# A change to a kernel

A Trainium2 kernel in raw Bass. Each change is traced through the code before it is run; then its result is given, and at the end why.

## The inputs

From the reference program:

~~~python
D_MODEL = 1024
BATCH = 1
SEQ = 256
DEPTH = 1
DEC_BATCH = 1
DEC_SEQ = 2048
PAST_LEN = 128
ATT_HEADS = 8
KV_HEADS = 2
HEAD_DIM = 64
GQA_GROUP = ATT_HEADS // KV_HEADS
ATT_W = ATT_HEADS * HEAD_DIM
WINDOW = 128
BLOCK = 128
N_BUCKETS = 32
MAX_DIST = 128
HY_CH = D_MODEL - ATT_W
SHORT_K = 3
FILTER_HIDDEN = 64
N_BANDS = 16
POS_DIM = 1 + 2 * N_BANDS
FAST_DECAY_PCT = 0.3
SLOW_DECAY_PCT = 1.5
DECAY_TARGET = 1e-2
IN_W = 3 * HY_CH + (ATT_HEADS + 2 * KV_HEADS) * HEAD_DIM
D_FF = -(-8 * D_MODEL // (3 * 256)) * 256
EPS = 1e-6
kernel_name = "hymba_style_hyena_window_gqa_encoder"
_drawn_inputs = setup_inputs
def setup_inputs(seed: int = 0) -> dict:
    key = jax.random.key(seed)
    ks = jax.random.split(key, 24)
    nrm = lambda k, shape, s: jax.random.normal(k, shape, jnp.float32) * s
    return {
        "x_prompt": nrm(ks[0], (BATCH, SEQ, D_MODEL), 1.0),
        "x_sample": nrm(ks[1], (DEC_BATCH, DEC_SEQ, D_MODEL), 1.0),
        "norm1": 1.0 + nrm(ks[2], (DEPTH, D_MODEL), 0.02),
        "w_in": nrm(ks[3], (DEPTH, D_MODEL, IN_W), D_MODEL ** -0.5),
        "conv_w": nrm(ks[4], (DEPTH, SHORT_K, 3 * HY_CH), SHORT_K ** -0.5),
        "conv_b": nrm(ks[5], (DEPTH, 3 * HY_CH), 0.02),
        "f_w1": nrm(ks[6], (DEPTH, POS_DIM, FILTER_HIDDEN), POS_DIM ** -0.5),
        "f_b1": nrm(ks[7], (DEPTH, FILTER_HIDDEN), 0.02),
        "f_freq": 1.0 + nrm(ks[8], (DEPTH, FILTER_HIDDEN), 0.02),
        "f_w2": nrm(ks[9], (DEPTH, FILTER_HIDDEN, FILTER_HIDDEN), FILTER_HIDDEN ** -0.5),
        "f_b2": nrm(ks[10], (DEPTH, FILTER_HIDDEN), 0.02),
        "f_w3": nrm(ks[11], (DEPTH, FILTER_HIDDEN, 2 * HY_CH), FILTER_HIDDEN ** -0.5),
        "hy_skip": nrm(ks[12], (DEPTH, HY_CH), 1.0),
        "q_gain": 1.0 + nrm(ks[13], (DEPTH, HEAD_DIM), 0.02),
        "k_gain": 1.0 + nrm(ks[14], (DEPTH, HEAD_DIM), 0.02),
        "sink": nrm(ks[15], (DEPTH, ATT_HEADS), 0.5),
        "rel_bias": nrm(ks[16], (N_BUCKETS, ATT_HEADS), 0.5),
        "hy_gain": 1.0 + nrm(ks[17], (DEPTH, HY_CH), 0.02),
        "at_gain": 1.0 + nrm(ks[18], (DEPTH, ATT_W), 0.02),
        "w_out": nrm(ks[19], (DEPTH, D_MODEL, D_MODEL), D_MODEL ** -0.5),
        "norm2": 1.0 + nrm(ks[20], (DEPTH, D_MODEL), 0.02),
        "w_gate_up": nrm(ks[21], (DEPTH, D_MODEL, 2 * D_FF), D_MODEL ** -0.5),
        "w_down": nrm(ks[22], (DEPTH, D_FF, D_MODEL), D_FF ** -0.5),
    }
def setup_inputs(seed=0):
    import zlib
    import numpy as np
    out = dict(_drawn_inputs(seed))
    spreads = {}
    factors = {'conv_b': 3.008,
     'f_b1': 3.137,
     'f_freq': 5.406,
     'f_b2': 2.736,
     'q_gain': 5.386,
     'k_gain': 5.625,
     'sink': 8.0,
     'hy_gain': 5.013,
     'at_gain': 5.449,
     'norm2': 5.226}
    for name, (base, spread) in spreads.items():
        noise = np.random.default_rng([zlib.crc32(name.encode()), seed]).standard_normal(out[name].shape)
        drawn = base * np.exp(spread * noise) if base else spread * noise
        out[name] = __import__('jax').numpy.asarray(drawn.astype(out[name].dtype))
    for name, factor in factors.items():
        out[name] = (out[name] * factor).astype(out[name].dtype)
    return out
~~~

## The kernel

This version passes the check below. Parts that the changes do not touch are left out, as marked.

~~~python
import math
from contextlib import ExitStack
import concourse.bass as bass
from concourse import mybir
P = 128
D = 1024
KT = D // P
LS, LP = 2048, 256
T = LS + LP
NTT = T // P
CH = 384
NCH = T // CH
HY = 512
CT = HY // P
HEADS, KVH, HD = 8, 2, 64
FF = 2816
# ... lines 17 to 27 left out
SB0 = 16512
# ... lines 29 to 61 left out
def triple(pe, out, still, moving, start, stop):
    pe.matmul(out, still[0], moving[0], start=start, stop=False)
    pe.matmul(out, still[0], moving[1], start=False, stop=False)
    return pe.matmul(out, still[1], moving[0], start=False, stop=stop)
# ... lines 66 to 89 left out
def front(nc, ctx, early, x, w_in, norm1, conv, gains, block_ones, ident_in, z, f_w1, f_w2, f_w3, f_cols, skip, decay, fwd, inv, p_fwd, p_inv, dft16,
          rel_bias, onehot, flip, row_dram, u_rows, y_rows, x0_dram, qk_dram, k2_dram, v2_dram, f_dram, kp_dram, k_dram, a_dram, z_dram):
    NG, ROUNDS = 3, 6
    GT = NTT // NG
    WD = GT * P + 4
# ... lines 95 to 140 left out
    def oc_free(engine, m):
        if m >= 2:
            g, at = (m - 2) // 10, (m - 2) % 10
# ... lines 144 to 218 left out
    xhi = pr.sb("xhi", [P, KT, WD], F32R)
    xlo = pr.sb("xlo", [P, KT, WD], F32R)
    raw = pr.sb("raw", [P, 2, KT, P])
    whi = pr.sb("whi", [P, 2, KT, P], F32R)
    wlo = pr.sb("wlo", [P, 2, KT, P], F32R)
# ... lines 224 to 267 left out
    uhi = ur.sb("uhi", [P, 2, HY], F32R)
    ulo = ur.sb("ulo", [P, 2, HY], F32R)
# ... lines 270 to 318 left out
    raw_in, w_high, w_low = r.sems("raw_in", 2), r.sem("w_high"), r.sem("w_low")
# ... lines 320 to 419 left out
    def sync(sp):
        def bring_x(n):
            if n >= 5:
                sp.wait_ge(x_turned, 2 * last_turn(n - 5) + 2)
            t = n % NTT
            sp.dma_start(xs[:, n % 5, :], x[t * P:(t + 1) * P, :]).then_inc(x_in[n % 5], 16)
        def bring_w(n):
            if n >= 2:
                sp.wait_ge(w_low, n - 1)
            pieces = columns(n)
            if len(pieces) == 1:
                col = pieces[0][0]
                for k in (0, 4):
                    sp.dma_start(raw[:, n % 2, k:k + 4, :], w_in[:, k:k + 4, col:col + P]).then_inc(raw_in[n % 2], 16)
            for col, size, to in pieces if len(pieces) > 1 else ():
                sp.dma_start(raw[:, n % 2, :, to:to + size], w_in[:, :, col:col + size]).then_inc(raw_in[n % 2], 16)
# ... lines 436 to 584 left out
    def gpsimd(pool):
# ... lines 586 to 590 left out
        def wave(half, layer):
            if half == 0:
                if layer == 0:
                    pool.wait_ge(f_consts, 16 * 7)
                    pool.tensor_tensor(w3[0:64, 0, :], w3in[0:64, 0, :], w3in[0:64, 1, :], ALU.add).then_inc(w3_sum, 1)
                    pool.tensor_tensor(w3[0:64, 1, :], w3in[0:64, 0, :], w3in[0:64, 1, :], ALU.subtract).then_inc(w3_sum, 1)
# ... lines 597 to 604 left out
            pool.tensor_scalar(w, a, 0.15915494309189535, ROUNDER, ALU.mult, ALU.add).then_inc(wrapped[1], 1)
            pool.wait_ge(wrapped[1], n + 1)
            pool.tensor_scalar(w, w, -ROUNDER, None, ALU.add).then_inc(wrapped[1], 1)
        def wave_mid(half, layer):
# ... lines 609 to 611 left out
            part = feat[0:64, NTT // 2:NTT, :].rearrange("p a b -> p (a b)")
            pool.wait_ge(wrapped[1], n + 2)
            pool.tensor_scalar(part, w, -TWO_PI_HI, None, ALU.mult).then_inc(wrapped[1], 1)
            pool.wait_ge(wrapped[1], n + 3)
            pool.tensor_tensor(a, part, a, ALU.add).then_inc(wrapped[1], 1)
            pool.wait_ge(wrapped[1], n + 4)
            pool.tensor_scalar(part, w, -TWO_PI_LO, None, ALU.mult).then_inc(wrapped[1], 1)
            pool.wait_ge(wrapped[1], n + 5)
            pool.tensor_tensor(a, part, a, ALU.add).then_inc(wrapped[1], 1)
# ... lines 621 to 676 left out
        def product_step(j):
# ... lines 678 to 683 left out
            pool.tensor_tensor(yf[:, 0, :], pa[:, 0, :], pb[:, 1, :], ALU.subtract).then_inc(y_summed, 1)
            pool.tensor_tensor(yf[:, 1, :], pa[:, 1, :], pb[:, 0, :], ALU.add).then_inc(y_summed, 1)
# ... lines 686 to 724 left out
    def tensor(pe):
# ... lines 726 to 780 left out
        def first_half(rd, i, c):
# ... lines 782 to 786 left out
            if c == 0:
                pe.wait_ge(w_low, first_unit(rd) + i + 1)
# ... lines 789 to 858 left out
        def u_step(t):
# ... lines 860 to 864 left out
            for c in range(2):
# ... lines 866 to 868 left out
                triple(pe, gen[:, 2 * (t % 2) + c, :], (ut[:, t % 2, 0, o], ut[:, t % 2, 1, o]), (uhi[:, t % 2], ulo[:, t % 2]), True, True).then_inc(u_spectral, 1)
# ... lines 870 to 936 left out
    def scalar(act):
# ... lines 938 to 946 left out
        def weights(n):
# ... lines 948 to 950 left out
            act.copy(whi[:, n % 2], raw[:, n % 2]).then_inc(w_high, 1)
        def turn(rd, j):
            q = turn_number(rd, j)
            if rd and j < 2:
                act.wait_ge(unit_done, 2 * first_unit(rd) - 1)
                if j == 0 and rd != NG:
                    act.copy(xhi[:, :, 0:1], xhi[:, :, GT * P:GT * P + 1].bitcast(F32)).then_inc(edge_high, 1)
            elif rd:
                act.wait_ge(unit_done, 2 * first_unit(rd))
            for h in range(2):
                act.wait_ge(x_turned, 2 * q + h + 1)
                got = turned[:, h, :].rearrange("p (k c) -> p k c", k=4)
                if j == GT:
                    act.copy(xhi[:, 4 * h:4 * h + 4, GT * P + 1:GT * P + 2], got[:, :, 0:1]).then_inc(x_high, 1)
                else:
                    act.copy(xhi[:, 4 * h:4 * h + 4, place(rd, j):place(rd, j) + P], got).then_inc(x_high, 1)
        def u_turn(e):
            was = v_event(e - 3)
            if was is not None:
# ... lines 970 to 972 left out
                act.copy(kvst[:, 0, :], turned[:, c, 0:CH]).then_inc(v_high, 1)
# ... lines 974 to 979 left out
            act.copy(ust[:, m % 2], turned[:, m % 2, 0:CH].rearrange("p (j c) -> p j c", j=3)).then_inc(u_copied, 1)
# ... lines 981 to 985 left out
        def evict(rd, i, c):
# ... lines 987 to 1028 left out
            if i == 7:
# ... lines 1030 to 1036 left out
                act.copy(kvst[:, 0, :], oc[:, c, :]).then_inc(k_high, 1)
        def wave(half, layer):
            if half == 0 and layer == 0:
                act.wait_ge(w3_sum, 4)
                act.copy(w3hi[:], w3[:]).then_inc(w3_high, 1)
        def wave_end(half, layer):
# ... lines 1043 to 1053 left out
            act.copy(feat[64:128, t, 0:1], feat[0:64, t, 0:1]).then_inc(feat_first, 1)
# ... lines 1055 to 1057 left out
        def feature_high(t):
            if t >= 2:
                act.wait_ge(made, t - 1)
            act.copy(fhi[:, t % 2, :], feat[:, t, :]).then_inc(f_high, 1)
        def part_out(w):
# ... lines 1063 to 1065 left out
            act.copy(out[:, w % 2, 0, :], gen[:, 2, :]).then_inc(copied_a, 1)
        def made_step(t):
            if t:
# ... lines 1069 to 1071 left out
                act.copy(hhi[:, (t - 1) % 2], h[:]).then_inc(h_high, 1)
# ... lines 1073 to 1081 left out
        def eighth_high(n):
# ... lines 1083 to 1086 left out
            act.copy(sahi[:, n // 2 % 2, o], sa[:, n // 2 % 2, o]).then_inc(a_high, 1)
# ... lines 1088 to 1090 left out
        def eighth(t, c):
# ... lines 1092 to 1098 left out
            act.copy(sout[:, t % 2, 0, :], gen[:, 2 * (t % 2), :]).then_inc(out_a, 1)
        def u_part(t):
# ... lines 1101 to 1103 left out
            act.copy(uhi[:, t % 2], us[:, t % 2]).then_inc(u_high, 1)
        def first_u():
            u_part(0)
        def u_step(t):
# ... lines 1108 to 1113 left out
            act.copy(uo[:, t % 2, 0, :], gen[:, 2 * (t % 2), :]).then_inc(uo_re, 1)
        def octet_high(t):
# ... lines 1116 to 1118 left out
            act.copy(ahi[:, t % 2], ha[:, t % 2]).then_inc(ha_high, 1)
        def y_part(j):
# ... lines 1121 to 1126 left out
            act.copy(yhi[:, j % 2], yf[:]).then_inc(y_high, 1)
# ... lines 1128 to 1132 left out
        def return_step(j):
            if j == NJ - 2:
                y_part(NJ - 1)
            if j >= 1:
                o = j - 1
                for c in range(2):
# ... lines 1139 to 1141 left out
                    act.copy(zo[:, o % 2, c, :], gen[:, 2 + c, :]).then_inc(z_copied, 1)
        def z_part(t):
# ... lines 1144 to 1146 left out
            act.copy(zhi[:, t % 2], iz[:, t % 2]).then_inc(z_high, 1)
        def first_z():
            z_part(0)
        def z_step(t):
# ... lines 1151 to 1155 left out
            act.copy(rows[:, t % 2, :], gen[:, t % 2, :]).then_inc(rows_copied, 1)
# ... lines 1157 to 1163 left out
    def vector(dve):
# ... lines 1165 to 1171 left out
        def weights(n):
            dve.wait_ge(w_high, n + 1)
            dve.tensor_tensor(wlo[:, n % 2], raw[:, n % 2], whi[:, n % 2].bitcast(F32), ALU.subtract).then_inc(w_low, 1)
        def turn(rd, j):
            q = turn_number(rd, j)
            if rd and j == 0:
                dve.wait_ge(unit_done, 2 * first_unit(rd) - 1)
                if rd == NG:
                    dve.memset(xhi[:, :, 0:1].bitcast(F32), 0.0).then_inc(edge_low, 1)
                    dve.memset(xlo[:, :, 0:1].bitcast(F32), 0.0).then_inc(edge_low, 1)
                else:
                    dve.tensor_copy(xlo[:, :, 0:1], xlo[:, :, GT * P:GT * P + 1].bitcast(F32)).then_inc(edge_low, 1)
            if not peeks(rd) and j == 2:
                dve.wait_ge(unit_done, 2 * first_unit(rd))
                dve.memset(xhi[:, :, 4 * P + 1:4 * P + 2].bitcast(F32), 0.0).then_inc(edge_low, 1)
                dve.memset(xlo[:, :, 4 * P + 1:4 * P + 2].bitcast(F32), 0.0).then_inc(edge_low, 1)
            for h in range(2):
# ... lines 1189 to 1194 left out
                dve.tensor_tensor(xlo[:, 4 * h:4 * h + 4, o], got, xhi[:, 4 * h:4 * h + 4, o].bitcast(F32), ALU.subtract).then_inc(x_low, 1)
# ... lines 1196 to 1204 left out
        def evict(rd, i, c):
            if is_hyena(rd, i):
                j = hyena_number(rd, i, c)
                n = CH + 2 if split_chunk(rd, c) else CH
                typ, k, at = (i % 2, i // 2, i % 2) if rd < NG else (2, x0_tile(i), x0_tile(i) % 2)
                w, to = cw[:, typ, k, :], cx[:, at, c, 0:n]
                dve.wait_ge(centred, j + 1)
                dve.scalar_tensor_tensor(to, acc[:, c, 0:n], w[:, 0:1], to, ALU.mult, ALU.add).then_inc(tapped, 1)
                dve.wait_ge(tapped, j + 1)
                dve.scalar_tensor_tensor(to, acc[:, c, 2:2 + n], w[:, 2:3], to, ALU.mult, ALU.add).then_inc(hyena_out, 1)
            elif 10 * (rd - NG) < query_number(rd, i, c) <= 10 * (rd - NG + 1):
                finish(query_number(rd, i, c) - 1)
            if rd >= NG and i == 7:
                dve.wait_ge(k_high, 2 * (rd - NG) + c + 1)
                dve.tensor_tensor(kvst[:, 1, :], oc[:, c, :], kvst[:, 0, :].bitcast(F32), ALU.subtract).then_inc(k_low, 1)
        def u_turn(e):
            was = v_event(e - 3)
            if was is not None:
                g, c = was[0] - NG, was[1]
                dve.wait_ge(v_high, 2 * g + c + 1)
                dve.tensor_tensor(kvst[:, 1, :], turned[:, c, 0:CH], kvst[:, 0, :].bitcast(F32), ALU.subtract).then_inc(v_low, 1)
        def wave(half, layer):
# ... lines 1227 to 1234 left out
            dve.tensor_scalar(thirds(a), mlp, cols[:, 2 * layer:2 * layer + 1], cols[:, 1:2], ALU.add, ALU.mult).then_inc(phased, 1)
# ... lines 1236 to 1238 left out
            dve.tensor_scalar(w, a, 0.15915494309189535, ROUNDER, ALU.mult, ALU.add).then_inc(wrapped[0], 1)
            dve.wait_ge(wrapped[0], 4 * layer + 1)
            dve.tensor_scalar(w, w, -ROUNDER, None, ALU.add).then_inc(wrapped[0], 1)
        def wave_mid(half, layer):
# ... lines 1243 to 1245 left out
            if layer:
                dve.wait_ge(w3_high, 1)
                dve.tensor_tensor(w3lo[:], w3[:], w3hi[:].bitcast(F32), ALU.subtract).then_inc(w3_low, 1)
            dve.wait_ge(wrapped[0], 4 * layer + 2)
            dve.scalar_tensor_tensor(a, w, -TWO_PI_HI, a, ALU.mult, ALU.add).then_inc(wrapped[0], 1)
            dve.wait_ge(wrapped[0], 4 * layer + 3)
            dve.scalar_tensor_tensor(a, w, -TWO_PI_LO, a, ALU.mult, ALU.add).then_inc(wrapped[0], 1)
# ... lines 1253 to 1255 left out
        def feature_low(t):
            dve.wait_ge(f_high, t + 1)
            dve.tensor_tensor(flo[:, t % 2, :], feat[:, t, :], fhi[:, t % 2, :].bitcast(F32), ALU.subtract).then_inc(f_low, 1)
# ... lines 1259 to 1268 left out
        def weigh_step(t):
            if t:
                dve.wait_ge(h_high, t)
                dve.tensor_tensor(hlo[:, (t - 1) % 2], h[:], hhi[:, (t - 1) % 2].bitcast(F32), ALU.subtract).then_inc(h_low, 1)
# ... lines 1273 to 1287 left out
        def eighth_low(n):
            s, o = n // 2 % 2, slice(n % 2 * 2, n % 2 * 2 + 2)
            dve.wait_ge(a_high, n + 1)
            dve.tensor_tensor(salo[:, s, o], sa[:, s, o], sahi[:, s, o].bitcast(F32), ALU.subtract).then_inc(a_low, 1)
# ... lines 1292 to 1303 left out
        def u_part(t):
            dve.wait_ge(u_high, t + 1)
            dve.tensor_tensor(ulo[:, t % 2], us[:, t % 2], uhi[:, t % 2].bitcast(F32), ALU.subtract).then_inc(u_low, 1)
# ... lines 1307 to 1316 left out
        def octet_low(t):
            dve.wait_ge(ha_high, t + 1)
            dve.tensor_tensor(alo[:, t % 2], ha[:, t % 2], ahi[:, t % 2].bitcast(F32), ALU.subtract).then_inc(ha_low, 1)
        def y_part(j):
            dve.wait_ge(y_high, j + 1)
            dve.tensor_tensor(ylo[:, j % 2], yf[:], yhi[:, j % 2].bitcast(F32), ALU.subtract).then_inc(y_low, 1)
# ... lines 1323 to 1337 left out
        def z_part(t):
            dve.wait_ge(z_high, t + 1)
            dve.tensor_tensor(zlo[:, t % 2], iz[:, t % 2], zhi[:, t % 2].bitcast(F32), ALU.subtract).then_inc(z_low, 1)
# ... lines 1341 to 1353 left out
        for part in (xhi, xlo):
            dve.memset(part[:, :, 0:1].bitcast(F32), 0.0).then_inc(set_up, 1)
            dve.memset(part[:, :, WD - 2:WD].bitcast(F32), 0.0).then_inc(set_up, 1)
# ... lines 1357 to 1379 left out
def mixers(nc, ctx, middle, spare, carried, finished, settled, sink, w_hy, w_at, hy_gain, at_gain, qk_dram, k2_dram, v2_dram, y_rows, x0_dram, x, h_dram, norm2, xt_dram, used_up):
# ... lines 1381 to 1386 left out
        return P if n in (0, NS) else 0
# ... lines 1388 to 1417 left out
    whi, wlo = z1.sb("whi", [P, KT, D], F32R), z1.sb("wlo", [P, KT, D], F32R)
# ... lines 1419 to 1421 left out
    raw = hx = z2.sb("raw", [P, 2, D])
# ... lines 1423 to 1447 left out
    consts, gains_in, set_up, w_in, w_high, w_low = r.sem("consts"), r.sem("gains_in"), r.sem("set_up"), r.sems("w_in", 2), r.sem("w_high"), r.sem("w_low")
# ... lines 1449 to 1461 left out
    def sync(sp, ahead, later):
# ... lines 1463 to 1467 left out
        def bring_w(k):
            if k >= 2:
                sp.wait_ge(w_low, k - 1)
            sp.dma_start(raw[:, k % 2, :], (w_hy if k < CT else w_at)[:, k % CT, :]).then_inc(w_in[k % 2], 16)
# ... lines 1472 to 1478 left out
        def bring_h(t):
# ... lines 1480 to 1482 left out
            else:
                sp.wait_ge(w_low, KT - 1 + t)
# ... lines 1485 to 1519 left out
    def gpsimd(pool, ahead, later):
# ... lines 1521 to 1547 left out
        def hyena_low(t):
# ... lines 1549 to 1551 left out
            pool.tensor_tensor(ylo[:, t % 2, 0:CT], yp[:], yhi[:, t % 2, 0:CT].bitcast(F32), ALU.subtract).then_inc(yh_low, 1)
            pool.wait_ge(yh_low, t + 1)
        def attention_low(t):
# ... lines 1555 to 1557 left out
            pool.tensor_tensor(ylo[:, t % 2, CT:KT], ao[:, t % 2], yhi[:, t % 2, CT:KT].bitcast(F32), ALU.subtract).then_inc(ya_low, 1)
# ... lines 1559 to 1563 left out
            pool.tensor_tensor(sq2[:], parts[:, :, 0:2], parts[:, :, 2:4], ALU.add).then_inc(gathered, 1)
# ... lines 1565 to 1602 left out
    def tensor(pe, later):
        finished(pe)
        uses = []
        def bank(free_sem, free_at):
            n = len(uses)
            if n >= 2:
                pe.wait_ge(*uses[n - 2])
            uses.append((free_sem, free_at))
            return n % 2
        def score_head(n, h):
# ... lines 1613 to 1624 left out
            still, at = qs[:, n % 2, 2 * (h % 4) + h // 4, :], k0
            while at < k0 + nk:
# ... lines 1627 to 1630 left out
                at = end
# ... lines 1632 to 1642 left out
        def weigh_unit(n, i):
# ... lines 1644 to 1653 left out
            triple(pe, acc[:, half, :], (vs2[:, 0, t % 6, :], vs2[:, 1, t % 6, :]), (phi[:, u % 2, :], plo[:, u % 2, :]), kb == 0, kb == nk - 1).then_inc(weighted, 1)
# ... lines 1655 to 1683 left out
        def mix_step(t, step):
# ... lines 1685 to 1687 left out
            if step == 0:
                pe.wait_ge(yh_low, t + 1)
                pe.wait_ge(ya_low, t + 1)
                if t == 0:
                    pe.wait_ge(w_low, KT)
# ... lines 1693 to 1700 left out
        for n in range(NB + 2):
            for i in range(units(n)):
# ... lines 1703 to 1712 left out
                part = turn_at(n, i)
# ... lines 1714 to 1728 left out
    def scalar(act, ahead, later):
        finished(act)
        def q_part(n):
# ... lines 1732 to 1737 left out
            act.copy(qs[:, n % 2], q[:]).then_inc(q_high, 1)
# ... lines 1739 to 1747 left out
        def p_part(n, i):
# ... lines 1749 to 1752 left out
            act.copy(phi[:, u % 2, :], turn[:, b, :]).then_inc(p_high, 1)
        def out_half(n, half):
# ... lines 1755 to 1759 left out
            act.copy(ao[rows, n % 2], acc[rows, half, :].rearrange("p (j c) -> p j c", j=4)).then_inc(outed, 1)
        def denominators(n):
# ... lines 1762 to 1764 left out
            act.copy(rdt[:], turn[:, banks[("rd", n)], :].rearrange("p (j c) -> p j c", j=4)).then_inc(rd_copied, 1)
        def hyena_high(t):
# ... lines 1767 to 1769 left out
            act.copy(yhi[:, t % 2, 0:CT], yp[:]).then_inc(yh_high, 1)
# ... lines 1771 to 1773 left out
        def attention_high(t):
# ... lines 1775 to 1777 left out
            act.copy(yhi[:, t % 2, CT:KT], ao[:, t % 2]).then_inc(ya_high, 1)
# ... lines 1779 to 1794 left out
        def weight_high(k):
            act.wait_ge(w_in[k % 2], 16 * (k // 2) + 16)
            if k == 0:
                act.wait_ge(gains_in, 48)
            act.activation(whi[:, k, :], raw[:, k % 2, :], ACT.Identity, scale=gain[:, k:k + 1]).then_inc(w_high, 1)
# ... lines 1800 to 1840 left out
    def vector(dve, ahead, later):
        finished(dve)
        def q_part(n):
            lower = slice(64, 128)
            dve.wait_ge(q_high, n + 1)
            dve.tensor_tensor(qs[lower, n % 2], q[lower], qs[lower, n % 2].bitcast(F32), ALU.subtract).then_inc(q_low, 1)
        def bias_head(n, h):
# ... lines 1848 to 1853 left out
            dve.tensor_tensor_reduce(out=prob[:, hidx % 3, h % 4, 0:nk * P], in0=score[:, h % 2, 0:nk * P], in1=bias[:, h, o:o + nk * P], scale=1.0, scalar=-3e38,
                                     op0=ALU.add, op1=ALU.max, accum_out=stat[:, n % 2, 0, h:h + 1]).then_inc(biased, 1)
            if h % 4 == 3:
                a = slice(h - 3, h + 1)
# ... lines 1858 to 1861 left out
            if h == HEADS - 1:
                dve.wait_ge(negated, 2 * n + 2)
                dve.tensor_tensor(stat[:, n % 2, 3, :], sk[:], stat[:, n % 2, 1, :], ALU.add).then_inc(shifted, 1)
        def denominators(n):
            dve.wait_ge(sunk, n + 1)
            dve.wait_ge(raised, 8 * n + 8)
            dve.tensor_tensor(stat[:, n % 2, 4, :], stat[:, n % 2, 2, :], stat[:, n % 2, 3, :], ALU.add).then_inc(totalled, 1)
            dve.wait_ge(totalled, n + 1)
            dve.reciprocal(stat[:, n % 2, 5, :], stat[:, n % 2, 4, :]).then_inc(inverted, 1)
        def p_part(n, i):
            u, b = unit_base(n) + i, banks[("unit", n, i)]
            dve.wait_ge(p_high, u + 1)
            dve.tensor_tensor(plo[:, u % 2, :], turn[:, b, :], phi[:, u % 2, :].bitcast(F32), ALU.subtract).then_inc(p_low, 1)
# ... lines 1875 to 1886 left out
        def add(t, a):
            half, m = a // 2, a % 2
            o = slice(512 * half, 512 * half + 512)
# ... lines 1890 to 1892 left out
            dve.scalar_tensor_tensor(hx[:, t % 2, o], mix[:, a % 2, :], norms[:, t % 2, 2 + m:3 + m], hx[:, t % 2, o], ALU.mult, ALU.add).then_inc(added, 1)
# ... lines 1894 to 1904 left out
        def weight_low(k):
            dve.wait_ge(w_high, k + 1)
            dve.scalar_tensor_tensor(wlo[:, k, :], raw[:, k % 2, :], gain[:, k:k + 1], whi[:, k, :].bitcast(F32), ALU.mult, ALU.subtract).then_inc(w_low, 1)
# ... lines 1908 to 1915 left out
        for n in range(NB + 2):
            for i in range(units(n)):
# ... lines 1918 to 1925 left out
                if mixes(n):
                    for step in mix_steps(n, i):
                        if step % 4 == 3:
                            add(n - 2, step // 4)
# ... lines 1930 to 1934 left out
                part = turn_at(n, i)
                if part in (0, 1):
                    keep(n - 3, part)
# ... lines 1938 to 1942 left out
                if k is not None:
# ... lines 1944 to 1951 left out
    def count_banks():
# ... lines 1953 to 1964 left out
        for at, use in enumerate(order):
            banks[use] = at % 2
    count_banks()
    done = weighted, unit_base(NB), mixed, added, x_out, stored, x_kept, handed_on, outed, rooted, scaled2
    return r, (sync, gpsimd, tensor, scalar, vector), done
def swiglu(nc, ctx, spare, done, xt_dram, h_dram, w_gate_up, w_down, y):
    NG, GT = 3, NTT // 3
    NC = FT // 2
# ... lines 1973 to 1979 stand in the diff
    X_STEP = {x: at for at, (_, _, x) in enumerate(STEPS)}
    X_HIGH = {x: at + 1 for at, x in enumerate((B11, B21, T1, B22, T2, T3, T4))}
    X_LOW_DVE = {x: at + 1 for at, x in enumerate((B11, T1, T2, T4))}
    X_LOW_POOL = {x: at + 1 for at, x in enumerate((B21, T3, B22))}
    U2, V, C11, U3, C22, C21, C12 = range(1, 8)
    BLOCKS = {C11: (0, 0), C22: (1, 1), C21: (1, 0), C12: (0, 1)}
# ... lines 1986 to 1988 left out
    def at(name, shape, where, dt=F32):
        return Place(nc, "ff", where).sb(name, shape, dt)
    def pair(name, shape, where):
        return at(name, shape, where, F32R), at(name + "_raw", shape, where)
    QUAD = [P, 4, WT // 2]
    spots = {("lo", B11): 82048, ("lo", B21): 88192, ("lo", T3): 94336, ("lo", B22): 100480, ("lo", T1): 106624,
             ("lo", T2): 163520, ("hi", B11): 169664, ("hi", T1): 175808,
             ("hi", T2): 133248, ("lo", T4): 139392, ("hi", B21): 145536, ("hi", T3): 151680,
# ... lines 1997 to 2004 stand in the diff
    dhi = at("dhi", [P, 2, D], 116864, F32R)
    dlo, draw = pair("dlo", [P, 2, D], 125056)
    silu = {c: at(f"silu{n}", [P, WT // 2], where) for n, (c, where) in enumerate(((C11, 112768), (C22, 114304), (C21, 157824), (C12, 159360)))}
    r1, u2, v5 = (at(n, [P, WT // 2], 181952 + 1536 * i) for i, n in enumerate(("r1", "u2", "v5")))
    banks01, down23, banks45, down67 = (r.ps(n, [P, 2, 512]) for n in ("banks01", "down23", "banks45", "down67"))
    def bank(b):
        return (banks01, banks45)[b // 2][:, b % 2, 0:WT // 2]
# ... lines 2012 to 2014 left out
        i, half = BLOCKS[c]
        return of[:, i, half * (WT // 2):(half + 1) * (WT // 2)]
    multiplied, copied, combined, bent, tempered, a_high, a_low = (r.sem(n) for n in ("multiplied", "copied", "combined", "bent", "tempered", "a_high", "a_low"))
    w_in, w_summed, w_high, w_low = r.sems("w_in", 2), r.sem("w_summed"), r.sem("w_high"), r.sem("w_low")
# ... lines 2019 to 2023 left out
        return 7 * s + what
    def step_done(s, at):
        return 7 * s + at + 1
    def first_of(g):
        return 2 * NC * g
# ... lines 2029 to 2044 stand in the diff
            if x == B11:
                for s in range(2):
                    sp.wait_ge(x_out[s], 16 * (GT // 2) * (g + 1))
            half, tok = {B11: (0, 0), T3: (0, 1), B21: (1, 0), B22: (1, 1)}[x]
            o = WT * g + WT // 2 * tok
            sp.dma_start(xraw[x][:], xt_dram[4 * half:4 * half + 4, :, o:o + WT // 2].rearrange("k p t -> p k t")).then_inc(x_in[x], 16)
# ... lines 2051 to 2057 left out
            t = GT * g + j
            sp.wait_ge(h_out[t % 2], 16 * (t // 2 + 1))
            sp.dma_start(h[j][:], h_dram[t]).then_inc(h_in[j], 16)
        def store(g, j):
            sp.wait_ge(added, NV * NC * (g + 1) - NV + 2 * j + 2)
            sp.dma_start(y[GT * g + j], h[j][:]).then_inc(stored[j % 2], 16)
# ... lines 2064 to 2079 stand in the diff
                if q and c == 0:
                    for j in range(GT):
                        store(g - 1, j)
                    for i in range(2):
                        bring_d(q, i)
# ... lines 2085 to 2092 stand in the diff
                        sp.wait_ge(h_out[s], 8 * NTT)
                    for i in range(2):
                        bring_d(q, i)
                    for j in range(GT):
                        bring_h(g, j)
                if c:
# ... lines 2099 to 2109 stand in the diff
                store(NG - 1, j)
            for j in range(2):
                sp.wait_ge(stored[j], 16 * (GT // 2) * NG)
        return ahead, main
    def gpsimd(pool):
# ... lines 2115 to 2130 stand in the diff
            pool.wait_ge(x_summed, 3 * g + 1)
            pool.tensor_tensor(xraw[T3][:], xraw[B22][:], xraw[T3][:], ALU.subtract).then_inc(x_summed_too, 1)
            pool.wait_ge(x_summed_too, g + 1)
        def x_part(g, x):
            pool.wait_ge(x_high, 7 * g + X_HIGH[x])
            if x == B21:
# ... lines 2137 to 2139 left out
            pool.tensor_tensor(xlo[x][:], xraw[x][:], xhi[x][:].bitcast(F32), ALU.subtract).then_inc(x_low_too, 1)
# ... lines 2141 to 2146 left out
        def turn_over(g):
            x_sum(g)
            for x in (B21, T3, B22):
# ... lines 2150 to 2153 left out
        def main(close):
# ... lines 2155 to 2158 left out
            for q in range(NQ):
# ... lines 2160 to 2164 left out
                if q + 1 < NQ:
                    sums(2 * q + 2)
                for n, b in enumerate((C11, C22, C21, C12)):
                    temper(q, n, b)
        return ahead, main
    def tensor(pe):
        def run(s):
            q, p = s // 2, s % 2
# ... lines 2173 to 2180 stand in the diff
                if at < 4 and s:
                    pe.wait_ge(combined, after(before, (U3, C22, C21, C12)[at]))
                if at == 4:
                    pe.wait_ge(copied, s + 1)
# ... lines 2185 to 2191 stand in the diff
            for v in range(NV):
                j, half = v // 2, v % 2
                if v == 0:
                    pe.wait_ge(a_low, 4 * q + 3)
                if v == NV // 2:
                    pe.wait_ge(a_low, 4 * q + 4)
                at_least(pe, added, NV * q + v - 3)
                for i in range(2):
                    tok, o = slice(j * P, (j + 1) * P), slice(512 * half, 512 * half + 512)
                    last = triple(pe, down(v), (ahi[:, i, tok], alo[:, i, tok]), (dhi[:, i, o], dlo[:, i, o]), i == 0, i == 1)
                last.then_inc(lowered, 1)
        def main(close):
            pe.wait_ge(outed, 2 * NTT)
            pe.wait_ge(rooted, NTT)
            for q in range(NQ):
# ... lines 2207 to 2217 left out
            lower(NQ - 1)
        return main
    def scalar(act):
        def copy_first(s):
            act.wait_ge(multiplied, step_done(s, 0))
            if s:
                act.wait_ge(combined, after(s - 1, C11))
            act.copy(r1[:], bank(0)).then_inc(copied, 1)
        def bend(q, c):
            act.wait_ge(combined, after(2 * q, c))
            act.activation(silu[c][:], silu[c][:], ACT.Silu).then_inc(bent, 1)
        def product_high(q, c):
            act.wait_ge(tempered, 4 * q + 1 + TURN[c])
            if c == C11:
                at_least(act, lowered, NV * q)
            act.copy(block(ahi, c), block(prod, c)).then_inc(a_high, 1)
# ... lines 2234 to 2246 stand in the diff
        def row_high(g, x):
            if x in (B11, B21, B22):
                act.wait_ge(x_in[x], 16 * g + 16)
            elif x == T3:
                act.wait_ge(x_summed_too, g + 1)
            else:
                act.wait_ge(x_summed, 3 * g + (T1, T2, T4).index(x) + 1)
            act.copy(xhi[x][:], xraw[x][:]).then_inc(x_high, 1)
        def ahead():
            act.wait_ge(handed_on, 1)
            weight_high(0, 0)
            row_high(0, B11)
            weight_high(0, 1)
        def main(close):
            act.wait_ge(mixed, 4 * NTT)
            for x in (B21, T1, B22, T2, T3, T4):
                row_high(0, x)
            for q in range(NQ):
                g, c = q // NC, q % NC
                if c == 0 and q:
                    for x in (T1, B22, T2, T3, T4):
# ... lines 2268 to 2282 left out
                if c and q + 1 < NQ:
# ... lines 2284 to 2286 left out
                if c == NC - 1 and g < NG - 1:
                    row_high(g + 1, B11)
# ... lines 2289 to 2294 left out
                if c == NC - 1 and g < NG - 1:
                    row_high(g + 1, B21)
# ... lines 2297 to 2299 left out
    def vector(dve):
        def second(s):
            dve.wait_ge(copied, s + 1)
            dve.wait_ge(multiplied, step_done(s, 2))
            dve.tensor_tensor(u2[:], r1[:], bank(2), ALU.add).then_inc(combined, 1)
            dve.wait_ge(combined, after(s, U2))
            dve.tensor_tensor(v5[:], u2[:], bank(1), ALU.add).then_inc(combined, 1)
        def third(s):
            dve.wait_ge(multiplied, step_done(s, 4))
            dve.wait_ge(combined, after(s, V))
            dve.tensor_tensor(u2[:], u2[:], bank(0), ALU.add).then_inc(combined, 1)
        def corner(s, c):
# ... lines 2312 to 2314 left out
            else:
                dve.wait_ge(multiplied, step_done(s, {C11: 3, C21: 5, C12: 6}[c]))
            if p == 0 and q:
                dve.wait_ge(tempered, 4 * (q - 1) + 1 + TURN[c])
            if p:
                at_least(dve, lowered, NV * q)
            to = block(prod, c) if p else silu[c][:]
            one, b = {C11: (r1, 3), C22: (u2, 1), C21: (u2, 2), C12: (v5, 3)}[c]
            dve.tensor_tensor(to, one[:], bank(b), ALU.add).then_inc(combined, 1)
        def product_low(q, c):
# ... lines 2325 to 2334 stand in the diff
        def add(q, v):
            j, half = v // 2, v % 2
            o = slice(512 * half, 512 * half + 512)
            if q % NC == 0 and half == 0:
                dve.wait_ge(h_in[j], 16 * (q // NC) + 16)
            dve.wait_ge(lowered, NV * q + v + 1)
            dve.tensor_tensor(h[j][:, o], h[j][:, o], down(v), ALU.add).then_inc(added, 1)
        def row_sum(g, x):
# ... lines 2343 to 2345 left out
            for need in ((B11, T3), (B22,), (B21,))[n]:
                dve.wait_ge(x_in[need], 16 * g + 16)
            one, other = ((T3, B11), (B22, T1), (B21, T2))[n]
            dve.tensor_tensor(xraw[x][:], xraw[one][:], xraw[other][:], ALU.subtract).then_inc(x_summed, 1)
        def row_low(g, x):
            dve.wait_ge(x_high, 7 * g + X_HIGH[x])
            if x != T4:
                dve.wait_ge(x_summed, 3 * g + (1, 2, 3)[(B11, T1, T2).index(x)])
            dve.tensor_tensor(xlo[x][:], xraw[x][:], xhi[x][:].bitcast(F32), ALU.subtract).then_inc(x_low, 1)
        def ahead():
# ... lines 2356 to 2358 left out
            row_low(0, B11)
            row_sum(0, T2)
            weight_low(0, 1)
        def main(close, keep_row):
# ... lines 2363 to 2367 left out
            for q in range(NQ):
                g, c = q // NC, q % NC
                if c == 0 and q:
                    row_sum(g, T1)
                    add(q - 1, 0)
                    add(q - 1, 1)
                    row_sum(g, T2)
                    row_sum(g, T4)
                    add(q - 1, 2)
                    add(q - 1, 3)
                    for n, x in enumerate((B11, T1, T2, T4)):
                        row_low(g, x)
                        add(q - 1, 4 + 2 * n)
                        add(q - 1, 5 + 2 * n)
# ... lines 2382 to 2395 left out
                if c:
                    for v in range(NV):
                        add(q - 1, v)
# ... lines 2399 to 2402 left out
                if c and q + 1 < NQ:
# ... lines 2404 to 2408 left out
                if c and q + 1 < NQ:
# ... lines 2410 to 2422 left out
            for v in range(NV):
                add(NQ - 1, v)
        return ahead, main
    return sync, gpsimd, tensor, scalar, vector
def build(nc, given, y):
    g = given
    w_in = g["w_in"].rearrange("(k p) c -> p k c", p=P)
# ... lines 2430 to 2435 left out
    with ExitStack() as ctx:
        with ExitStack() as early:
            front_sems, spare, front_on, carried, finished, settled = front(
                nc, ctx, early, g["x"], w_in, g["norm1"], g["conv"], g["gains"], g["t_block_ones"], g["t_ident"], g["t_z"], g["f_w1"], g["f_w2"], g["f_w3"],
# ... lines 2440 to 2446 left out
        ff_on = swiglu(nc, ctx, used_up, done, xt_dram, h_dram, g["w_gate_up"].rearrange("(k p) c -> p k c", p=P), g["w_down"].rearrange("(f p) c -> p f c", p=P),
# ... lines 2448 to 2547 left out
~~~

## The check

Each version is built for the chip and then run in the instruction-level simulator with its race detector on. The run must end, and the outputs must be finite and agree with the reference within bounds. A version can fail by a data race, a semaphore race, a deadlock, NaN or inf, wrong values, a read of memory that it has not written, or a refusal by the build. The simulator fills memory that was never written with NaN and refuses most reads of bytes that still belong to an earlier tile.

## Change 1, to the kernel above

~~~diff
--- before.py
+++ after.py
@@ -1973,7 +1973,7 @@
     NQ = NG * NC
     NV = 2 * GT
     WT = GT * P
-    A11, A12, A22, S3, S1, S2, S4 = range(7)
+    A12, A22, A11, S3, S1, S2, S4 = range(7)
     B11, B21, B22, T3, T1, T2, T4 = range(7)
     STEPS = ((0, A11, B11), (1, S1, T1), (2, S2, T2), (3, A12, B21), (0, S3, T3), (2, A22, T4), (3, S4, B22))
     W_STEP = {w: at for at, (_, w, _) in enumerate(STEPS)}
@@ -1997,8 +1997,8 @@
              ("hi", B22): 69760, ("hi", T4): 75904}
     xhi = [at(f"xhi{x}", QUAD, spots["hi", x], F32R) for x in range(7)]
     xlo, xraw = zip(*(pair(f"xlo{x}", QUAD, spots["lo", x]) for x in range(7)))
-    whi = [at("ghi", [P, 7, 4, P], 186560, F32R), at("uhi", [P, 7, 4, P], SB0, F32R)]
-    wlo, wraw = zip(pair("glo", [P, 7, 4, P], 186560 + 14336), pair("ulo", [P, 7, 4, P], SB0 + 14336))
+    whi = [at("ghi", [P, 4, 7, P], 186560, F32R), at("uhi", [P, 4, 7, P], SB0, F32R)]
+    wlo, wraw = zip(pair("glo", [P, 4, 7, P], 186560 + 14336), pair("ulo", [P, 4, 7, P], SB0 + 14336))
     h = [at(f"h{j}", [P, D], (45184, 49280, 53376, 215232, 219328, 223424)[j]) for j in range(GT)]
     ahi = at("ahi", [P, 2, WT], 57472, F32R)
     alo, prod = pair("alo", [P, 2, WT], 63616)
@@ -2029,16 +2029,16 @@
     def x_counter(x):
         return x_low if x in X_LOW_DVE else x_low_too
     def sync(sp):
-        def bring_w(s, w):
+        def bring_w(s, half):
             q, p = s // 2, s % 2
             c = q % NC
             if s >= 2:
-                sp.wait_ge(multiplied, step_done(s - 2, W_STEP[w]))
+                sp.wait_ge(multiplied, step_done(s - 2, W_STEP[(S3, A22)[half]]))
             else:
                 at_least(sp, mixed, 4 * NTT * p)
-            i, half = {A11: (0, 0), A12: (0, 1), S3: (1, 0), A22: (1, 1)}[w]
-            col = FF * p + (2 * c + i) * P
-            sp.dma_start(wraw[p][:, w], w_gate_up[:, 4 * half:4 * half + 4, col:col + P]).then_inc(w_in[p], 16)
+            col = FF * p + 2 * c * P
+            sp.dma_start(wraw[p][:, :, 2 - 2 * half:4 - 2 * half].rearrange("p k i c -> p k (i c)"),
+                         w_gate_up[:, 4 * half:4 * half + 4, col:col + 2 * P]).then_inc(w_in[p], 16)
         def bring_x(g, x):
             if g:
                 sp.wait_ge(multiplied, step_done(first_of(g) - 1, X_STEP[x]))
@@ -2064,16 +2064,15 @@
         def ahead():
             sp.wait_ge(handed_on, 1)
             sp.wait_ge(weighted, all_weighted)
-            for w in (A11, S3, A22):
-                bring_w(0, w)
+            for half in range(2):
+                bring_w(0, half)
             for x in (B11, T3):
                 bring_x(0, x)
-            bring_w(0, A12)
             for x in (B22, B21):
                 bring_x(0, x)
         def main(close):
-            for w in (A11, S3, A22, A12):
-                bring_w(1, w)
+            for half in range(2):
+                bring_w(1, half)
             close()
             for q in range(NQ):
                 g, c = q // NC, q % NC
@@ -2085,8 +2084,8 @@
                     for j in range(GT):
                         bring_h(g, j)
                 if q + 1 < NQ:
-                    for w in (A11, A12, S3, A22):
-                        bring_w(2 * q + 2, w)
+                    for half in range(2):
+                        bring_w(2 * q + 2, half)
                 if q == 0:
                     for s in range(2):
                         sp.wait_ge(x_out[s], 8 * NTT)
@@ -2099,11 +2098,15 @@
                     for i in range(2):
                         bring_d(q, i)
                 turning = c == NC - 1 and g < NG - 1
-                for w, x in ((A11, B11), (A12, B21), (S3, T3), (A22, None)):
-                    if turning and x is not None:
-                        bring_x(g + 1, x)
-                    if q + 1 < NQ:
-                        bring_w(2 * q + 3, w)
+                if turning:
+                    bring_x(g + 1, B11)
+                    bring_x(g + 1, B21)
+                if q + 1 < NQ:
+                    bring_w(2 * q + 3, 0)
+                if turning:
+                    bring_x(g + 1, T3)
+                if q + 1 < NQ:
+                    bring_w(2 * q + 3, 1)
                 if turning:
                     bring_x(g + 1, B22)
             for j in range(GT):
@@ -2115,16 +2118,16 @@
         def sums(s):
             q, p = s // 2, s % 2
             raw = wraw[p]
-            pool.wait_ge(w_in[p], 64 * (q + 1))
+            pool.wait_ge(w_in[p], 32 * (q + 1))
             if s >= 2:
                 pool.wait_ge(multiplied, step_done(s - 2, 6))
-            pool.tensor_tensor(raw[:, S1], raw[:, S3], raw[:, A22], ALU.add).then_inc(w_summed, 1)
+            pool.tensor_tensor(raw[:, :, S1], raw[:, :, S3], raw[:, :, A22], ALU.add).then_inc(w_summed, 1)
             pool.wait_ge(w_summed, 4 * s + 1)
-            pool.tensor_tensor(raw[:, S2], raw[:, S1], raw[:, A11], ALU.subtract).then_inc(w_summed, 1)
+            pool.tensor_tensor(raw[:, :, S2], raw[:, :, S1], raw[:, :, A11], ALU.subtract).then_inc(w_summed, 1)
             pool.wait_ge(w_summed, 4 * s + 2)
-            pool.tensor_tensor(raw[:, S3], raw[:, A11], raw[:, S3], ALU.subtract).then_inc(w_summed, 1)
+            pool.tensor_tensor(raw[:, :, S3], raw[:, :, A11], raw[:, :, S3], ALU.subtract).then_inc(w_summed, 1)
             pool.wait_ge(w_summed, 4 * s + 3)
-            pool.tensor_tensor(raw[:, S4], raw[:, A12], raw[:, S2], ALU.subtract).then_inc(w_summed, 1)
+            pool.tensor_tensor(raw[:, :, S4], raw[:, :, A12], raw[:, :, S2], ALU.subtract).then_inc(w_summed, 1)
             pool.wait_ge(w_summed, 4 * s + 4)
         def x_sum(g):
             pool.wait_ge(x_in[B22], 16 * g + 16)
@@ -2173,8 +2176,6 @@
             g, before = q // NC, s - 1
             for at, (b, w, x) in enumerate(STEPS):
                 if at == 0:
-                    pe.wait_ge(w_low, 2 * s + 1)
-                if at == 1:
                     pe.wait_ge(w_low, 2 * s + 2)
                 if s == first_of(g):
                     pe.wait_ge(x_counter(x), (4 if x in X_LOW_DVE else 3) * g + (X_LOW_DVE[x] if x in X_LOW_DVE else X_LOW_POOL[x]))
@@ -2185,7 +2186,7 @@
                 if at > 4:
                     pe.wait_ge(combined, after(s, U2 if at == 5 else C11))
                 for k in range(4):
-                    last = triple(pe, bank(b), (whi[p][:, w, k, :], wlo[p][:, w, k, :]), (xhi[x][:, k, :], xlo[x][:, k, :]), k == 0, k == 3)
+                    last = triple(pe, bank(b), (whi[p][:, k, w, :], wlo[p][:, k, w, :]), (xhi[x][:, k, :], xlo[x][:, k, :]), k == 0, k == 3)
                 last.then_inc(multiplied, 1)
         def lower(q):
             pe.wait_ge(d_low, 2 * q + 2)
@@ -2234,13 +2235,13 @@
         def weight_high(s, part):
             q, p = s // 2, s % 2
             if part == 0:
-                act.wait_ge(w_in[p], 64 * (q + 1))
+                act.wait_ge(w_in[p], 32 * (q + 1))
                 if s >= 2:
                     act.wait_ge(multiplied, step_done(s - 2, 5))
-                act.copy(whi[p][:, 0:3], wraw[p][:, 0:3]).then_inc(w_high, 1)
+                act.copy(whi[p][:, :, 0:2], wraw[p][:, :, 0:2]).then_inc(w_high, 1)
             else:
                 act.wait_ge(w_summed, 4 * s + 4)
-                act.copy(whi[p][:, 3:7], wraw[p][:, 3:7]).then_inc(w_high, 1)
+                act.copy(whi[p][:, :, 2:7], wraw[p][:, :, 2:7]).then_inc(w_high, 1)
         def down_high(q, i):
             act.wait_ge(d_in[i], 16 * (q + 1))
             act.copy(dhi[:, i, :], draw[:, i, :]).then_inc(d_high, 1)
@@ -2325,10 +2326,10 @@
             dve.wait_ge(a_high, 4 * q + 1 + TURN[c])
             dve.tensor_tensor(block(alo, c), block(prod, c), block(ahi, c).bitcast(F32), ALU.subtract).then_inc(a_low, 1)
         def weight_low(s, part):
-            p, o = s % 2, slice(0, 3) if part == 0 else slice(3, 7)
+            p, o = s % 2, slice(0, 2) if part == 0 else slice(2, 7)
             dve.wait_ge(w_high, 2 * s + 1 + part)
             dve.wait_ge(w_summed, 4 * s + 4)
-            dve.tensor_tensor(wlo[p][:, o], wraw[p][:, o], whi[p][:, o].bitcast(F32), ALU.subtract).then_inc(w_low, 1)
+            dve.tensor_tensor(wlo[p][:, :, o], wraw[p][:, :, o], whi[p][:, :, o].bitcast(F32), ALU.subtract).then_inc(w_low, 1)
         def down_low(q, i):
             dve.wait_ge(d_high, 2 * q + i + 1)
             dve.tensor_tensor(dlo[:, i, :], draw[:, i, :], dhi[:, i, :].bitcast(F32), ALU.subtract).then_inc(d_low, 1)
~~~

### Trace

1. The diff in order.
- Weight names renumbered: A12=0, A22=1, A11=2, S3=3, S1=4, S2=5, S4=6.
- `whi`, `wlo`, `wraw` go from `[P, 7, 4, P]` to `[P, 4, 7, P]`, at the same addresses.
- `bring_w(s, half)` replaces `bring_w(s, w)`: two DMAs per `s` instead of four, with a new destination view, a new source width and new `multiplied` waits.
- `ahead` and `main` of sync: new issue order, `bring_x` calls included.
- `sums`: count 64 becomes 32; operands are strided.
- PE: `w_low` waits merged at step 0; operand indices swapped.
- `weight_high`, `weight_low`: the parts become slots 0:2 and 2:7; count 32.

2. Does each block land under its right name? The old map was A11 (0,0), A12 (0,1), S3 (1,0), A22 (1,1) as (i, half). New half 0 writes `2 - 2 * half:4 - 2 * half` = 2:4, which is A11 for i=0 and S3 for i=1. Half 1 writes 0:2, which is A12 for i=0 and A22 for i=1. The column start `FF * p + 2 * c * P` with width 2P covers i=0 then i=1. All four match.

3. Is the DMA view legal? `wraw[p][:, :, 2:4]` has steps k=896, i=128, c=1 in elements. Merging `(i c)` gives a run of 256 at step 1. Source and destination are both [128, 4, 256]. Dim 0 is the partition and later dims step inside the row (3·896+512 = 3200 of 3584 elements), as the Trainium skill's DMA page requires. It is 512 runs of 1 KiB over 16 engines, far from the descriptor limit.

4. Size: 7·4·128·4 = 14336 bytes either way, so the neighbours at 186560+14336 and SB0+14336 do not move.

5. Semaphore counts. Each `s` adds 2·16 = 32 to `w_in[p]`. For s=0, q=0: 32; s=2, q=1: 64; the last, q=NQ-1: 32·NQ. Both `sums` and `weight_high` wait `32 * (q + 1)`. Could a DMA of `s+2` help meet the count of `s`? `bring_w(s+2, 0)` waits `step_done(s, 4)`, and those matmuls follow `w_low` 2s+2, which needs `w_summed` 4s+4, which comes after the full `w_in`. So no mixing: the two DMAs sharing the semaphore are only ever awaited together.

6. DMA write against earlier readers. `W_STEP`: A11 0, S1 1, S2 2, A12 3, S3 4, A22 5, S4 6. Half 0 overwrites A11 and S3 and waits `W_STEP[S3]` = 4, the later of 0 and 4. Half 1 overwrites A12 and A22 and waits 5, the later of 3 and 5. The tensor engine page states that matmuls complete in program order, so the later step covers the earlier. ACT and Pool reads of the old raw data precede `w_low`, hence those matmuls.

7. `sums`. It waits `step_done(s - 2, 6)`, so overwriting S1, S2, S4 and S3 follows every read of the old weights. By value: S1=S3+A22, S2=S1-A11, S3=A11-S3, S4=A12-S2, unchanged, each separated by a `w_summed` wait. Operands are [128, 4, 128] in SBUF, legal for GpSimd.

8. Question: does `weight_high` part 0 read raw data that Pool changes? Slots 0:2 are A12 and A22, which `sums` only reads. Its writes to `whi` slots 0:2 need A12 (step 3) and A22 (step 5) of `s-2` finished; it waits `step_done(s - 2, 5)`. Part 1 takes slots 2:7, now with A11, and waits `w_summed` 4s+4, which follows step 6 of `s-2`. S3 is read after its in-place change, as intended. All seven slots are covered: 2+5.

9. `weight_low` overwrites raw in place. Part 0 waits `w_high` 2s+1 (ACT has read 0:2) and `w_summed` 4s+4 (Pool has read A12 and A22). Part 1 waits `w_high` 2s+2. While DVE writes slots 0:2, ACT may read slots 2:7. In each k block these are elements 0–255 and 256–895, so no byte is shared, though the two regions interleave over k. The printed front does the same sort of thing with column slices of `xhi`. How the detector treats interleaved patterns is not shown; by bytes there is no overlap.

10. PE. Step 0 uses A11, now in part 1, so `w_low` 2s+2 at `at == 0` is what it needs, and later steps follow it. The index `[:, k, w, :]` gives a contiguous [128,128] stationary operand. `x` operands and banks are untouched.

11. Does the stronger wait at step 0 close a cycle? Step 1 already needed 2s+2, so only something that waits on step 0 of `s` alone and stands ahead of part 1 of `s` could stall. Printed candidates are `copy_first(s)` on ACT (`step_done(s, 0)`) and `bring_x(g+1, B11)`. In the printed `ahead`, part 0, `row_high(0, B11)`, part 1 stand together with no `copy_first`. `bring_x(g+1, B11)` waits on s = 2q+1, whose weights were fetched in the trip before. The ACT and DVE loop lines placing later weight parts are left out. `weight_high(s, 0)` for s>=2 needs only step 5 of `s-2`, so it runs a set ahead; nothing printed places `copy_first(s)` between the parts.

12. Sync order. A turning trip issues waits on s=2q+1 at steps 0 (B11), 3 (B21), 4 (half 0), 4 (T3), 5 (half 1), 6 (B22): non-decreasing. `bring_w(2q+2, ·)` ends at step 5 of 2q, the same maximum as the former list. No wait here depends on a later DMA of this queue: the matmuls of 2q+1 use weights and rows already fetched.

13. `ahead`: A12 used to be issued after the `bring_x(0, B11)` wait on `x_out` (3 stores per parity). Now all four slots, spread over k, are written after `handed_on` and `weighted` only. Could those bytes still be in use by the mixers? A11, S3 and A22 went into this same tile under only those two waits. The extra `x_out` wait concerns the first six tiles and reads of `xt_dram`, while `weighted` at `all_weighted` comes after the last attention unit, with `mix_step` running about two tiles behind. The mixer tile that owned these bytes is in left-out lines; nothing printed shows it live past `all_weighted`.

14. Weighing. No value, count or ordering fault was found. The riskiest new access is PE's read of A11 from part 1, closed by `pe.wait_ge(w_low, 2 * s + 2)` at step 0; next is the widened early DMA into `wraw[0]`, guarded by `weighted`. What remains is in left-out placement lines. The forecast is that the version passes.

Verdict before the run: it passes the check (chance of passing: 86 in 100).

### Result

The version passed the check. It also gave the right result on a Trainium2 chip.

## Why change 1 passed

A near version failed with a data race:

~~~text
RaceCondition: Single-core race (core 0)
READ(ff_ghi_174) without proper synchronization with prior op WRITE(ff_ghi_174) which is Activation instruction #1149, but this READ is only synchronized with Activation instructions through #1148.
Prior Instruction I-24320 : ACT TensorCopy wait:S[hy_masked]>=4 out=[dt.float32r@ff_ghi_174_set+256:[[3584, 128], [896, 4], [1, 640]]] in=[dt.float32@ff_glo_raw_177_set+256:[[3584, 128], [896, 4], [1, 640]]]  update:S[hy_kv_stored]++1
[cut]
~~~

From that version to this one:

~~~diff
--- before.py
+++ after.py
@@ -2177,6 +2177,4 @@
             for at, (b, w, x) in enumerate(STEPS):
                 if at == 0:
-                    pe.wait_ge(w_low, 2 * s + 1)
-                if at == 1:
                     pe.wait_ge(w_low, 2 * s + 2)
                 if s == first_of(g):
~~~

The easiest place to break was the first product of each weight set. `STEPS` starts with `(0, A11, B11)`, and the renumbering moves A11 from slot 0 to slot 2. `weight_high` and `weight_low` now cut at 0:2 and 2:7, so A11 belongs to part 1. The second `w_low` increment of set s covers that part. At `at == 0` PE now waits for `2 * s + 2`. `weight_low(s, 1)` itself waits for `w_high` at 2s+2, so this one wait orders both `whi` and `wlo` before the matmul. Steps 1 to 6 follow on the same queue.

The near version kept `2 * s + 1` at step 0, which proves only part 0. Its message names an ACT write of `ff_ghi_174` at offset 256 with `[896, 4], [1, 640]`: slots 2 to 6 in each of four k blocks, exactly `whi[p][:, :, 2:7]`. The line that prints the reader is cut; it is likely the PE matmul of step 0. Its order reaches only Activation #1148, while the write is #1149.

In the kernel before the change A11 was slot 0 and part 0 was 0:3, so 2s+1 sufficed there. The deciding rule, that a read by another engine needs a wait covering its own producer, shows in the code and the message.

The trace in hindsight. The forecast was right. Step 10 decided it: A11 now sits in part 1, and 2s+2 at step 0 covers it. Steps 11 and 13 rested partly on left-out lines: where the loops place later weight parts, and which mixer tile owned the bytes that the early DMA writes. Step 9 left open how the detector treats interleaved slot ranges. The pass settles all three for the simulator: no hang, no read of another tile's bytes, and no race reported between slots 0:2 and 2:7. The chip run gave the right result as well, which shows no fault there but does not prove every order.

To carry over. When renumbering slots moves an operand from one producer part to another, recheck the first consumer's wait count against the part that now writes that operand, for the high and low copies alike.
